# A change to a kernel

A Trainium2 kernel in raw Bass. Each change is traced through the code before it is run; then its result is given, and at the end why.

## The inputs

From the reference program:

~~~python
D_MODEL = 1024
BATCH = 1
SEQ = 256
DEPTH = 1
DEC_BATCH = 8
DEC_SEQ = 4
PAST_LEN = 2048
PAGE_SIZE = 128
HG_HEADS = 4
HG_DK = 128
HG_DV = 128
HG_WIDTH_K = HG_HEADS * HG_DK
HG_WIDTH_V = HG_HEADS * HG_DV
HG_CHUNK = 64
AT_HEADS = 8
AT_DH = 64
AT_WIDTH = AT_HEADS * AT_DH
MOBA_BLOCK = 256
MOBA_TOPK = 3
Q_BLOCK = 128
ROPE_THETA = 10000.0
D_FF = -(-8 * D_MODEL // (3 * 256)) * 256
EPS = 1e-6
IN_SIZES = (HG_WIDTH_K, HG_WIDTH_K, HG_WIDTH_V, HG_WIDTH_V, AT_WIDTH, AT_WIDTH, AT_WIDTH, D_MODEL, D_MODEL)
IN_COLS = sum(IN_SIZES)
kernel_name = "hybrid_hgrn2_moba_decoder_step"
_drawn_inputs = setup_inputs
def setup_inputs(seed: int = 0) -> dict:
    key = jax.random.key(seed)
    ks = jax.random.split(key, 24)
    f32 = jnp.float32
    n_pages = PAST_LEN // PAGE_SIZE
    n_pool = (5 * DEC_BATCH * n_pages + 3) // 4
    def nrm(k, shape, scale):
        return jax.random.normal(k, shape, f32) * scale
    def gain(k, shape):
        return 1.0 + 0.02 * jax.random.normal(k, shape, f32)
    page_table = jax.random.permutation(ks[7], n_pool)[:DEC_BATCH * n_pages].reshape(DEC_BATCH, n_pages).astype(jnp.int32)
    return {
        "x_prompt": nrm(ks[0], (BATCH, SEQ, D_MODEL), 1.0),
        "x_sample": nrm(ks[1], (DEC_BATCH, DEC_SEQ, D_MODEL), 1.0),
        "c_prompt": nrm(ks[2], (BATCH, D_MODEL), 1.0),
        "c_sample": nrm(ks[3], (DEC_BATCH, D_MODEL), 1.0),
        "state_hgrn": nrm(ks[4], (DEPTH, DEC_BATCH, HG_HEADS, HG_DK, HG_DV), 0.5),
        "cache_k": nrm(ks[5], (DEPTH, n_pool, PAGE_SIZE, AT_HEADS, AT_DH), 1.0),
        "cache_v": nrm(ks[6], (DEPTH, n_pool, PAGE_SIZE, AT_HEADS, AT_DH), 1.0),
        "page_table": page_table,
        "hg_lb": nrm(ks[8], (DEPTH + 1, HG_WIDTH_K), 1.0),
        "w_ada": nrm(ks[9], (DEPTH, D_MODEL, 6 * D_MODEL), 0.5 * D_MODEL ** -0.5),
        "b_ada": nrm(ks[10], (DEPTH, 6 * D_MODEL), 0.01),
        "g_pre1": gain(ks[11], (DEPTH, D_MODEL)),
        "g_post1": gain(ks[12], (DEPTH, D_MODEL)),
        "w_in": nrm(ks[13], (DEPTH, D_MODEL, IN_COLS), D_MODEL ** -0.5),
        "g_onorm": gain(ks[14], (DEPTH, HG_DV)),
        "w_proj_a": nrm(ks[15], (DEPTH, HG_WIDTH_V, D_MODEL), HG_WIDTH_V ** -0.5),
        "w_proj_b": nrm(ks[16], (DEPTH, AT_WIDTH, D_MODEL), AT_WIDTH ** -0.5),
        "w_out": nrm(ks[17], (DEPTH, D_MODEL, D_MODEL), D_MODEL ** -0.5),
        "g_pre2": gain(ks[18], (DEPTH, D_MODEL)),
        "g_post2": gain(ks[19], (DEPTH, D_MODEL)),
        "w_gu": nrm(ks[20], (DEPTH, D_MODEL, 2 * D_FF), D_MODEL ** -0.5),
        "w_down": nrm(ks[21], (DEPTH, D_FF, D_MODEL), D_FF ** -0.5),
    }
def setup_inputs(seed=0):
    import zlib
    import numpy as np
    out = dict(_drawn_inputs(seed))
    spreads = {}
    factors = {'g_pre1': 2.971, 'g_post1': 8.0, 'g_onorm': 8.0, 'g_pre2': 22.618, 'g_post2': 31.822}
    for name, (base, spread) in spreads.items():
        noise = np.random.default_rng([zlib.crc32(name.encode()), seed]).standard_normal(out[name].shape)
        drawn = base * np.exp(spread * noise) if base else spread * noise
        out[name] = __import__('jax').numpy.asarray(drawn.astype(out[name].dtype))
    for name, factor in factors.items():
        out[name] = (out[name] * factor).astype(out[name].dtype)
    return out
~~~

## The kernel

This version passes the check below. Parts that the changes do not touch are left out, as marked.

~~~python
from contextlib import ExitStack
import numpy as np
import concourse.bass as bass
from concourse import mybir
F32 = mybir.dt.float32
F32R = mybir.dt.float32r
I32 = mybir.dt.int32
U8 = mybir.dt.uint8
ALU = mybir.AluOpType
ACT = mybir.ActivationFunctionType
AX = mybir.AxisListType.X
P = 128
D = 1024
DT = D // P
TP = 256
NSEQ, TS = 8, 4
TSA = NSEQ * TS
T = TP + TSA
CC = 1 + NSEQ
HH, DK = 4, 128
AH, DH = 8, 64
PAIRS = AH // 2
PAST, PAGE = 2048, 128
NPG = PAST // PAGE
MB = 256
NB = PAST // MB
TOPK = 3
DFF = 2816
EPS = 1e-6
NEG = -1.0e30
INW = 5632
PT_ = INW // P
HQ, HF, HI, HG, AQ, AK, AV, UA, UB = 0, 4, 8, 12, 16, 20, 24, 28, 36
NSLOT = 4
BK = 4
BC = 512
# ... lines 37 to 42 left out
def constants():
# ... lines 44 to 57 left out
    half = DH // 2
# ... lines 59 to 67 left out
    c["causal"] = np.where(p[None, :] <= p[:, None], 0.0, NEG)
    own = np.full((P, NSEQ, TSA), NEG)
    for r in range(32):
        for b in range(NSEQ):
            for k in range(r % TS + 1):
                own[r, b, b * TS + k] = 0
    c["own"] = own.reshape(P, -1)
# ... lines 75 to 81 stand in the diff
    for k, v in c.items():
        at[k] = (n, n + v.shape[1])
        n += v.shape[1]
    return np.concatenate(list(c.values()), 1).astype(np.float32), at
def level_masks():
    s, t = np.arange(P)[:, None], np.arange(P)[None, :]
    lv = [(s // (2 * m) == t // (2 * m)) & (s % (2 * m) < m) & (t % (2 * m) >= m) for m in LEVELS]
    return np.stack(lv + [s == t], 1).astype(np.int32)
def build(nc, inp, out):
# ... lines 91 to 95 left out
    def sb(name, shape, dt=F32, over=None, off=0):
        nonlocal base
        size = int(np.prod(shape[1:])) * (1 if dt == U8 else 4)
        if over is None:
            o = base
            base += (size + 31) // 32 * 32
        else:
            o = place[over][0] + off
            assert off + size <= place[over][1], (name, off + size, place[over])
        place[name] = (o, size)
        return nc.alloc_sbuf_tensor_at(name, shape, dt, offset=o)
    const = sb("const", [P, NCONST])
    def C(name, rows=P):
        a, e = at[name]
        return const[0:rows, a:e]
# ... lines 111 to 119 left out
    stat = sb("stat", [P, 400])
    nmx = sb("nmx", [P, 2, 2])
    den = sb("den", [P, 2, 2])
    vtok = sb("vtok", [P, 3, AH * DH])
    pgt = sb("pgt", [1, NSEQ * NPG], I32)
    ring = sb("ring", [P, NSLOT, BK * BC])
    sb("split_area", [P, 4 * BK * BC])
    sb("proj_area", [P, PT_, T])
    sb("a_area", [P, 2, DT, T])
    sb("s_area", [P, 2, DT, T])
# ... lines 130 to 133 left out
    TB = T * 4
# ... lines 135 to 137 left out
    proj = sb("proj", [P, PT_, T], F32, "proj_area")
# ... lines 139 to 141 left out
    h_hi = sb("h_hi", [P, DT, T], F32R, "a_area")
    h_lo = sb("h_lo", [P, DT, T], F32R, "a_area", DT * TB)
    h32 = sb("h32", [P, DT, T], F32, "s_area")
    sq = sb("sq", [P, DT, T], F32, "s_area", DT * TB)
    arow = sb("arow", [2 * CC, BC], F32, "w_area")
    lvl_i = sb("lvl_i", [P, 8, P], I32, "w_area", BC * 4)
# ... lines 148 to 155 stand in the diff
    hb = sb("hb", [P, HH, T], F32, "split_area", 16384)
    hx = [sb(f"hx{i}", [P, HH, T], F32, "split_area", 16384 + (1 + i) * HH * TB) for i in range(2)]
    D0 = sb("D0", [P, HH, DK], F32, "split_area", 16384 + 3 * HH * TB)
    hkt = sb("hkt", [P, HH, T], F32, "proj_area", AV * TB)
    hktok = sb("hktok", [P, 2, HH, DK], F32, "a_area", 12288)
    hvtok = sb("hvtok", [P, 2, HH, DK], F32, "proj_area", HI * TB)
    hks = sb("hks", [TSA, HH, DK], F32, "proj_area", AV * TB)
    hvs = sb("hvs", [TSA, HH, DK], F32, "proj_area", AV * TB + 2048)
    S0 = sb("S0", [P, NSEQ, HH, DK], F32, "w_area")
    Sfin = sb("Sfin", [P, HH, DK], F32, "s_area", 2 * HH * TB)
    vms = sb("vms", [TSA, NSEQ, DK], F32, "s_area", 2 * HH * TB + 2048)
    om = sb("om", [P, AH, DH], F32, "s_area", 3 * HH * TB)
    pa = sb("pa", [P, 2, 384], F32, "proj_area", HF * TB)
    paT = sb("paT", [P, 384], F32, "proj_area", HF * TB + 3072)
    oa_hi = sb("oa_hi", [P, HH, T], F32R, "s_area")
    oa_lo = sb("oa_lo", [P, HH, T], F32R, "s_area", HH * TB)
    ob_hi = sb("ob_hi", [P, PAIRS, T], F32R, "s_area", 2 * HH * TB)
    ob_lo = sb("ob_lo", [P, PAIRS, T], F32R, "s_area", 3 * HH * TB)
    m_hi = sb("m_hi", [P, DT, T], F32R, "a_area")
    m_lo = sb("m_lo", [P, DT, T], F32R, "a_area", DT * TB)
    f_hi = sb("f_hi", [P, DFF // P, T], F32R, "proj_area")
    f_lo = sb("f_lo", [P, DFF // P, T], F32R, "proj_area", DFF // P * TB)
# ... lines 178 to 182 left out
    ps = nc.alloc_psum_tensor("ps", [P, 8, 512], F32)
    made = {}
    def sem(name):
        if name not in made:
            made[name] = nc.alloc_semaphore(name)
        return made[name]
    def over(ap, axis, n):
        a = ap.unsqueeze(axis)
        shape = list(a.shape)
        shape[axis] = n
        return a.broadcast_to(shape)
    ident, ones, fold = C("ident"), C("ones"), C("fold")
    pools = {k: inp[k] for k in ("cache_k", "cache_v")}
# ... lines 196 to 201 stand in the diff
        A_ORDER += [("ada", 4 + i), ("in", 1 + i)]
    A_ORDER += [("ada", 11), ("in", 8), ("in", 9), ("in", 10)]
    KV_SLOT = [(NA + j) % NSLOT for j in range(4)]
    B0 = NA + 64
    def w_src(name, row, col, rows=BK * P, width=BC):
# ... lines 207 to 215 left out
    with block:
        @block.sync
        def _(sp):
# ... lines 219 to 290 left out
            for half in range(2):
                c = slice(half * 512, half * 512 + 512)
                for tt in (0, 2, 1):
                    sp.wait_ge(sem("y_tok1" if tt == 1 else "y_tok02"), half + 1 if tt == 1 else 2 * half + 1 + tt // 2)
# ... lines 295 to 300 left out
        def _(pool):
# ... lines 302 to 314 left out
            for i, n in enumerate((4, 2, 1)):
                if i:
                    pool.wait_ge(sem("x_folded"), i)
                pool.tensor_tensor(sq[:, 0:n, :], sq[:, 0:n, :], sq[:, n:2 * n, :], ALU.add).then_inc(sem("x_folded"), 1)
            pool.wait_ge(sem("lo_split"), 16)
            for half in range(2):
                pool.wait_ge(sem("hi_split"), 16 + half + 1)
# ... lines 322 to 331 left out
            pool.dma_start(out["v_prompt"][0, 0].rearrange("(t p) h d -> p t (h d)", p=P), vtok[:, 0:2, :]).then_inc(sem("v_stored"), 16)
            pool.dma_start(out["v_sample"][0].rearrange("b t h d -> (b t) (h d)"), vtok[0:TSA, 2, :]).then_inc(sem("v_stored"), 16)
            def queries(b, levels=0):
# ... lines 335 to 346 left out
                ins.then_inc(sem("wq_ready"), 1)
                pool.wait_ge(sem("wq_ready"), b + 1)
# ... lines 349 to 390 left out
            pool.wait_ge(sem("k_stored"), 32)
            h_lower(1)
        @block.scalar
        def _(act):
            step = [0]
            def link(ins):
                step[0] += 1
                ins.then_inc(sem("act_step"), 1)
                act.wait_ge(sem("act_step"), step[0])
# ... lines 400 to 403 left out
            def hi(w, landed, s, count, par, rows=BK):
                act.wait_ge(sem(f"{landed}{s}"), count)
                for half in range(2):
                    if not isinstance(w, int) or w >= 2:
                        act.wait_ge(sem("w_used"), w * 2 + (half - 3))
# ... lines 409 to 417 left out
            def evac_in(g, w):
                for j in range(4):
# ... lines 420 to 423 left out
                    act.activation(proj[:, bass.ds(g * 4 + j, 1), :], ps[:, j:j + 1, 0:T], ACT.Copy).then_inc(sem("tile_out"), 1)
# ... lines 425 to 435 left out
            for g in range(1, 4):
# ... lines 437 to 439 left out
                if g == 2:
                    act.wait_ge(sem("x_sum"), 1)
                    act.wait_ge(sem("const0_landed"), 16)
                    act.activation(rs[:, :], ps[:, 7, 0:T], ACT.Sqrt, scale=1.0 / D, bias=C("eps")).then_inc(sem("root"), 1)
# ... lines 444 to 455 left out
            act.activation(lbt[:, 1:3, :], lbt[:, 1:3, :], ACT.Exp).then_inc(sem("lb_exp"), 1)
# ... lines 457 to 479 left out
            act.activation(vtok[0:TSA, 2, :], ps[0:TSA, 6, :], ACT.Copy).then_inc(sem("v_tok"), 1)
            keys(0, 1)
            act.activation(proj[:, HF:HF + 4, :], proj[:, HF:HF + 4, :], ACT.Sigmoid).then_inc(sem("sig_f"), 1)
# ... lines 483 to 489 left out
            act.dma_start(out["k_prompt"][0, 0].rearrange("(t p) h d -> p t (h d)", p=P), ktok[:, 0:2, :]).then_inc(sem("k_stored"), 16)
            act.dma_start(out["k_sample"][0].rearrange("b t h d -> (b t) (h d)"), ktok[0:TSA, 2, :]).then_inc(sem("k_stored"), 16)
            act.activation(proj[:, UA:UA + 16, :], proj[:, UA:UA + 16, :], ACT.Sigmoid).then_inc(sem("sig_u"), 1)
            act.activation(proj[:, HG:HG + 4, :], proj[:, HG:HG + 4, :], ACT.Silu).then_inc(sem("silu_g"), 1)
            act.wait_ge(sem("f_ready"), 1)
            act.activation(hkt[:, :, :], proj[:, HF:HF + 4, :], ACT.Ln).then_inc(sem("logf"), 1)
            keys(1, 0, 1)
            act.wait_ge(sem("b_ready"), 1)
            act.activation(hqt[:, :, :], hb[:, :, :], ACT.Exp).then_inc(sem("eb"), 1)
            keys(1, 2)
            act.wait_ge(sem("kd_ready"), 1)
            act.activation(hkt[:, :, :], hkt[:, :, :], ACT.Exp).then_inc(sem("ekd"), 1)
            def scores(b):
                act.wait_ge(sem("kt_used"), 4 * (b + 1))
                act.activation(S[:, b, 0:512], ps[:, b % 2, :], ACT.Copy).then_inc(sem("scores_out"), 1)
            def level_exp(li):
                r = TP if LEVELS[li] > 2 else T
                act.wait_ge(sem("lv_diff"), li + 1)
                act.activation(hx[li % 2][:, :, 0:r], hx[li % 2][:, :, 0:r], ACT.Exp).then_inc(sem("lv_exp"), 1)
# ... lines 509 to 518 left out
            act.activation(hvs[:, :, :], ps[0:TSA, 7, :].rearrange("p (h d) -> p h d", h=HH), ACT.Copy).then_inc(sem("h_tok"), 1)
# ... lines 520 to 532 left out
            def value_pages(b, *blocks):
                for j in blocks:
                    if b == 0:
                        act.wait_ge(sem("key_slots"), 4 * NSEQ - 3 + j)
                    else:
# ... lines 538 to 565 stand in the diff
                act.wait_ge(sem("pv_done"), 2 * a + 2)
                act.activation(proj[:, AQ + a, 0:TP], ps[:, 7, 0:TP], ACT.Copy).then_inc(sem("ob_p"), 1)
            for h in range(AH + 1):
                if h == 0:
                    value_pages(3, 3)
                else:
                    value_pages(4 + (h - 1) // 2, 2 * ((h - 1) % 2), 2 * ((h - 1) % 2) + 1)
                if h == 5:
                    act.wait_ge(sem("oa_ready"), HH)
                    act.activation(oa_hi[:, :, :], proj[:, HQ:HQ + 4, :], ACT.Copy).then_inc(sem("oab_hi"), 1)
# ... lines 576 to 589 left out
            def hi_b(w, rows=BK):
                n = w + 64
                s = n % NSLOT
                before = (NA + NSLOT - 1 - s) // NSLOT + (2 if w >= 76 else 0)
                hi(w, "w_landed", s, 16 * (before + (n - (B0 if w < 76 else 76 + 64)) // NSLOT + 1), w % 2, rows)
            act.wait_ge(sem("oa_ready"), HH)
# ... lines 596 to 602 stand in the diff
                act.activation(m_hi[:, 4 * cg:4 * cg + 4, :], proj[:, UA + 4 * cg:UA + 4 * cg + 4, :], ACT.Copy).then_inc(sem("m_hi"), 1)
            def y_evac(cg):
                for j in range(4 * cg, 4 * cg + 4):
# ... lines 606 to 609 left out
                    act.activation(proj[:, j, :], ps[:, j % 4, 0:T], ACT.Copy).then_inc(sem("y1_out"), 1)
            hi_b(47)
            hi_b(48)
            act.wait_ge(sem("state_s"), HH)
            for g in range(4):
                act.dma_start(out["state_s"][0, 2 * g:2 * g + 2].rearrange("b h d e -> d b h e"), S0[:, 2 * g:2 * g + 2]).then_inc(sem("st_stored"), 16)
# ... lines 616 to 627 left out
            act.activation(rs[:, :], ps[:, 4, 0:T], ACT.Sqrt, scale=1.0 / D, bias=C("eps")).then_inc(sem("root"), 1)
# ... lines 629 to 632 left out
            act.activation(rs[:, :], ps[:, 5, 0:T], ACT.Sqrt, scale=1.0 / D, bias=C("eps")).then_inc(sem("root"), 1)
# ... lines 634 to 671 left out
            act.activation(rs[:, :], ps[:, 4, 0:T], ACT.Sqrt, scale=1.0 / D, bias=C("eps")).then_inc(sem("root"), 1)
            for half in range(2):
                act.wait_ge(sem("y_turned"), half + 1)
                act.activation(ytok[:, 0, half * 512:(half + 1) * 512], ps[:, YB[0] + half, :], ACT.Copy).then_inc(sem("y_tok02"), 1)
                act.activation(ytok[0:TSA, 2, half * 512:(half + 1) * 512], ps[0:TSA, YB[2] + half, :], ACT.Copy).then_inc(sem("y_tok02"), 1)
        @block.vector
        def _(dve):
            step = [0]
            def link(ins):
                step[0] += 1
                ins.then_inc(sem("dve_step"), 1)
                dve.wait_ge(sem("dve_step"), step[0])
            def lo(w, s, par, rows=BK):
                for half in range(2):
                    dve.wait_ge(sem("hi_split"), w * 2 + (half + 1))
# ... lines 687 to 690 left out
            def mod_add(g):
                dve.wait_ge(sem("mod_rows_turned"), g + 1)
                dve.tensor_tensor(modT[:, bass.ds(g * 4, 4), :], ps[:, 5, 0:4 * CC].rearrange("p (k c) -> p k c", c=CC),
                                  over(cols[:, bass.ds(g * 4 + R_ADA, 4)], 2, CC), ALU.add).then_inc(sem("mod_ready"), 1)
            def mark(ins):
                step[0] += 1
                ins.then_inc(sem("dve_step"), 1)
                return step[0]
            def need(n):
                dve.wait_ge(sem("dve_step"), n)
# ... lines 701 to 727 left out
            dve.tensor_tensor(sq[:, :, :], xT[:, :, :], xT[:, :, :], ALU.mult).then_inc(sem("x_sq"), 1)
            for g in range(1, 4):
# ... lines 730 to 732 left out
                if g == 2:
                    dve.wait_ge(sem("root"), 1)
                    dve.reciprocal(rs[:, :], rs[:, :]).then_inc(sem("rs_ready"), 1)
# ... lines 736 to 757 left out
            for j, (t0, scale) in enumerate(((AQ, DH ** -0.5), (AK, 1.0))):
# ... lines 759 to 763 left out
                dve.tensor_tensor(x, x, sq[:, 4 * j:4 * j + 4, :], ALU.add).then_inc(sem("roped"), 1)
# ... lines 765 to 781 left out
            dve.tensor_copy(Qrep[:, :, :, :].rearrange("p a s t -> p s a t"), ps[:, 7, :].rearrange("p (s a t) -> p s a t", s=4, a=PAIRS)).then_inc(sem("q_spread"), 1)
            dve.wait_ge(sem("own_scored"), 1)
            link(dve.memset(S[:, :, 512:SW], NEG))
            dve.tensor_tensor(S[0:32, :, 512:SW], ps[0:32, 2, 0:256].rearrange("p (b k) -> p b k", b=NSEQ),
                              C("own", 32).rearrange("p (b k) -> p b k", b=NSEQ), ALU.add).then_inc(sem("own_out"), 1)
            def turn_keys(u):
                dve.wait_ge(sem(f"k_landed{u % 4}"), (u // 4 + 1) * 64)
                if u >= 2:
                    dve.wait_ge(sem("kt_used"), u - 1)
                dve.transpose(KT[:, u % 2, :, :], ring[:, KV_SLOT[u % 4], :].rearrange("p (g n) -> p g n", n=512)).then_inc(sem("key_slots"), 1)
            def st(k, n=NSEQ * NB):
# ... lines 793 to 799 stand in the diff
                dve.wait_ge(sem("scores_out"), b + 1)
                dve.tensor_reduce(gpart[:, b * NB:(b + 1) * NB], cached[:, b], AX, ALU.add).then_inc(sem("gate_parts"), 1)
                dve.tensor_reduce(bmax[:, b * NB:(b + 1) * NB], cached[:, b], AX, ALU.max)
            def keep(gi):
                dve.wait_ge(sem("gram_done"), gi + 1)
                if gi:
                    dve.wait_ge(sem("kept"), gi)
# ... lines 807 to 827 left out
            dve.tensor_scalar(kin, kin, -1.0, 1.0, ALU.mult, ALU.add).then_inc(sem("kin_ready"), 1)
# ... lines 829 to 836 left out
            dve.tensor_tensor(ks, bs[:, :, :, TS - 1:TS].broadcast_to([P, HH, NSEQ, TS]), bs, ALU.subtract).then_inc(sem("kd_ready"), 1)
# ... lines 838 to 844 left out
            dve.tensor_tensor(hqt[:, :, :], hqt[:, :, :], q, ALU.mult).then_inc(sem("qt_ready"), 1)
            turn_keys(5)
            dve.wait_ge(sem("ekd"), 1)
            dve.wait_ge(sem("kin_ready"), 1)
            dve.tensor_tensor(hkt[:, :, :], hkt[:, :, :], kin, ALU.mult).then_inc(sem("kt_ready"), 1)
            turn_keys(6)
# ... lines 851 to 900 stand in the diff
                    dve.wait_ge(sem("o_done"), 1)
                eb = over(stat[:, 332 + NSEQ * h:332 + NSEQ * (h + 1)], 2, DK)
                link(dve.tensor_tensor(S0[:, :, h, :], S0[:, :, h, :], eb, ALU.mult))
                if h == 0:
                    for hh in range(HH):
                        ins = dve.scalar_tensor_tensor(Sfin[:, hh, :], D0[:, hh, :], stat[:, 328 + hh:329 + hh], ps[:, 7, hh * DK:(hh + 1) * DK], ALU.mult, ALU.add)
                    ins.then_inc(sem("state_p"), 1)
                dve.wait_ge(sem("ds_done"), h + 1)
# ... lines 909 to 922 stand in the diff
                    dve.wait_ge(sem("silu_g"), 1)
# ... lines 924 to 935 stand in the diff
                    dve.wait_ge(sem("pa_turned"), h - 1)
                dve.wait_ge(sem("pa_scored"), h + 1)
                dve.tensor_tensor(pa[:, h % 2, 0:P], ps[:, bank, 0:P], C("causal"), ALU.add)
                dve.tensor_copy(pa[:, h % 2, P:2 * P], ps[:, bank, P:2 * P])
                link(dve.tensor_tensor(pa[:, h % 2, 2 * P:3 * P], ps[:, bank, 2 * P:3 * P], C("causal"), ALU.add))
                dve.tensor_reduce(nmx[:, h % 2, 0:1], pa[:, h % 2, 0:P], AX, ALU.max, negate=True)
                dve.tensor_reduce(nmx[:, h % 2, 1:2], pa[:, h % 2, P:3 * P], AX, ALU.max, negate=True).then_inc(sem("pa_masked"), 1)
            def pa_norm(h):
                dve.wait_ge(sem("pa_exp"), h + 1)
# ... lines 945 to 961 stand in the diff
                u = proj[:, (UA, UB)[j] + 4 * cg:(UA, UB)[j] + 4 * cg + 4, :]
                dve.wait_ge(sem("w_used"), 2 * (46 + 2 * cg + j + 1))
                dve.tensor_tensor(u, ps[:, 4 * j:4 * j + 4, 0:T], u, ALU.mult).then_inc(sem("gated"), 1)
            def merge(cg):
                ua, ub = proj[:, UA + 4 * cg:UA + 4 * cg + 4, :], proj[:, UB + 4 * cg:UB + 4 * cg + 4, :]
                dve.wait_ge(sem("gated"), 2 * cg + 2)
                dve.tensor_tensor(ua, ua, ub, ALU.add).then_inc(sem("merged"), 1)
            def m_lower(cg):
                dve.wait_ge(sem("m_hi"), cg + 1)
                dve.tensor_tensor(m_lo[:, 4 * cg:4 * cg + 4, :], proj[:, UA + 4 * cg:UA + 4 * cg + 4, :],
                                  m_hi[:, 4 * cg:4 * cg + 4, :].bitcast(F32), ALU.subtract).then_inc(sem("m_lo"), 1)
            def y1_squares(cg):
# ... lines 974 to 980 stand in the diff
            lo_b(47)
            dve.wait_ge(sem("sig_u"), 1)
# ... lines 983 to 1005 left out
            def product(g, base):
# ... lines 1007 to 1009 left out
                dve.tensor_tensor(fu[:, :, :], ps[:, base + 2:base + 4, 0:T], fa[:, :, :], ALU.mult).then_inc(sem("fu_ready"), 1)
# ... lines 1011 to 1024 left out
            def y2_squares(cg):
                for a, e in ((0, 4),) if cg == 0 else ((4, 5), (5, 6), (6, 7), (7, 8)):
                    dve.wait_ge(sem("y2_out"), e)
                    dve.tensor_tensor(sq[:, a:e, :], y2[:, a:e, :], y2[:, a:e, :], ALU.mult).then_inc(sem("y2_sq"), 1)
# ... lines 1029 to 1043 left out
            for half in range(2):
                dve.wait_ge(sem("y_turned"), half + 1)
                dve.tensor_copy(ytok[:, 1, half * 512:(half + 1) * 512], ps[:, YB[1] + half, :]).then_inc(sem("y_tok1"), 1)
        @block.tensor
        def _(pe):
# ... lines 1049 to 1071 left out
            def dense(w, par, x_hi, x_lo, kts, first, last, done, bank0=0, free=None, rows=BK):
                for half in range(2):
                    pe.wait_ge(sem("lo_split"), w * 2 + (half + 1))
# ... lines 1075 to 1101 left out
            pe.transpose(ps[:, 6, 0:R_ALL], prow[0:R_ALL, :], C("ident", R_ALL)[:, 0:R_ALL]).then_inc(sem("rows_turned"), 1)
# ... lines 1103 to 1160 left out
            def cached_keys(u):
                b, j = u // 4, u % 4
                if j == 0:
                    pe.wait_ge(sem("wq_ready"), b + 1)
                    if b >= 2:
                        pe.wait_ge(sem("scores_out"), b - 1)
                pe.wait_ge(sem("key_slots"), u + 1)
                for c in range(16):
                    ins = pe.matmul(ps[:, b % 2, j * P:(j + 1) * P], Wq[:, b % 2, c * P:(c + 1) * P], KT[:, u % 2, :, c * 32:(c + 1) * 32],
# ... lines 1170 to 1190 stand in the diff
                    for tt in range(3):
                        rows = P if tt < 2 else TSA
                        bank = b0 + tt if tt < 2 else 6 + (b0 // 4)
# ... lines 1194 to 1196 left out
            def gram(gi):
                li = gi - 1
                if gi == 0:
                    pe.wait_ge(sem("h_tok"), 1)
                else:
                    pe.wait_ge(sem("lv_ready"), li + 1)
                if gi >= 2:
                    pe.wait_ge(sem("kept"), gi - 1)
# ... lines 1205 to 1212 left out
            def hgrn_states():
# ... lines 1214 to 1217 left out
                ins.then_inc(sem("d_done"), 1)
            def hgrn_out():
                pe.wait_ge(sem("d0_ready"), 1)
                pe.wait_ge(sem("qt_ready"), 1)
                for h in range(HH):
                    for tt in range(2):
                        dst = ps[:, 4 + tt, h * P:(h + 1) * P]
                        pe.matmul(dst, hvtok[:, tt, h, :], hA[:, tt, h, :], start=True, stop=tt == 0)
                        if tt:
                            pe.matmul(dst, D0[:, h, :], hqt[:, h, P:TP], start=False, stop=True)
            def hgrn_sample_out(h):
                pe.wait_ge(sem("s0_landed"), 64)
                pe.matmul(ps[:, 6, h * TSA:(h + 1) * TSA], hvs[:, h, :], hAs[:, h, :], start=True, stop=False, skip_group_check=True)
                for b in range(NSEQ):
                    c = h * TSA + b * TS
                    ins = pe.matmul(ps[:, 6, c:c + TS], S0[:, b, h, :], hqt[:, h, TP + b * TS:TP + (b + 1) * TS], start=False, stop=b == NSEQ - 1, skip_group_check=True)
                if h == HH - 1:
# ... lines 1235 to 1240 stand in the diff
                    ins = pe.matmul(ps[:, 2 + g, :], hks[:, h, :], vms[:, 4 * g:4 * g + 4, :], start=True, stop=True)
                ins.then_inc(sem("ds_done"), 1)
            def o_sum():
                pe.wait_ge(sem("o_sq"), 1)
                for tt in range(3):
# ... lines 1246 to 1259 stand in the diff
                bank = 4 + h % 2
                if h == 0:
                    pe.wait_ge(sem("o_root"), 1)
                if h >= 2:
                    pe.wait_ge(sem("pa_masked"), h - 1)
                qt, kt = proj[rows, AQ + h // 2, :], proj[rows, AK + h // 2, :]
                pe.matmul(ps[:, bank, 0:P], qt[:, 0:P], kt[:, 0:P], start=True, stop=True)
                pe.matmul(ps[:, bank, P:3 * P], qt[:, P:TP], kt[:, 0:TP], start=True, stop=True).then_inc(sem("pa_scored"), 1)
# ... lines 1268 to 1274 left out
            def pa_values(h):
# ... lines 1276 to 1280 left out
                rows = slice(64 * (h % 2), 64 * (h % 2) + 64)
                v = lambda tt: vtok[:, tt, h * DH:(h + 1) * DH]
                pe.matmul(ps[rows, 7, 0:P], v(0), paT[:, 0:P], start=True, stop=True)
                pe.matmul(ps[rows, 7, P:TP], v(0), paT[:, P:2 * P], start=True, stop=False)
                pe.matmul(ps[rows, 7, P:TP], v(1), paT[:, 2 * P:3 * P], start=False, stop=True).then_inc(sem("pv_done"), 1)
            pe.wait_ge(sem("v_tok"), 1)
# ... lines 1287 to 1307 stand in the diff
                if k < AH:
                    pa_scores(k)
                if 2 <= k <= AH + 1:
                    pa_values(k - 2)
            k = 0
            for b in range(NSEQ):
                for j in range(4):
                    values(b, j)
                    if (b, j) in after:
                        after[b, j]()
# ... lines 1318 to 1333 stand in the diff
            pe.wait_ge(sem("gated"), 3)
            pe.wait_ge(sem("m_lo"), 1)
            def sum_squares(src, which, first, last, bank, done, each=None):
                for i, k in enumerate(which):
# ... lines 1338 to 1410 left out
~~~

## The check

Each version is built for the chip and then run in the instruction-level simulator with its race detector on. The run must end, and the outputs must be finite and agree with the reference within bounds. A version can fail by a data race, a semaphore race, a deadlock, NaN or inf, wrong values, a read of memory that it has not written, or a refusal by the build. The simulator fills memory that was never written with NaN and refuses most reads of bytes that still belong to an earlier tile.

## Change 1, to the kernel above

~~~diff
--- before.py
+++ after.py
@@ -75,7 +75,7 @@
     tie = (np.arange(NB)[None, :] < np.arange(NB)[:, None]).astype(float)
     c["tie"] = np.tile(tie.reshape(1, -1), (P, 1))
     c["ownhead"] = (p[:, None] % 32 // TS == np.arange(AH)[None, :]).astype(float)
-    c["sumheads"] = ((p[:, None] // 32 == np.arange(16)[None, :] // TS) & (p[:, None] % TS == np.arange(16)[None, :] % TS)).astype(float)
+    c["sumrows"] = (p[:, None] % TS == np.arange(TS)[None, :]).astype(float)
     c["seq"] = (p[:, None] // TS == np.arange(NSEQ)[None, :]).astype(float)
     at, n = {}, 0
     c["pad"] = np.zeros((P, -sum(v.shape[1] for v in c.values()) % 8))
@@ -148,8 +148,8 @@
     Qrep = sb("Qrep", [P, PAIRS, 4, TSA], F32, "a_area")
     Qbd = sb("Qbd", [P, PAIRS, NSEQ, 32], F32, "hA")
     ktok = sb("ktok", [P, 3, AH * DH], F32, "a_area", 6144)
-    cmp1 = sb("cmp1", [P, NSEQ, NB, NB], F32, "a_area", 6144)
-    cmp2 = sb("cmp2", [P, NSEQ, NB, NB], F32, "a_area", 8192)
+    cmp1 = sb("cmp1", [P, NSEQ // 2, NB, NB], F32, "split_area", 16384 + HH * TB)
+    cmp2 = sb("cmp2", [P, NSEQ // 2, NB, NB], F32, "split_area", 16384 + HH * TB + 1024)
     S = sb("S", [P, NSEQ, SW], F32, "s_area")
     Wq = sb("Wq", [P, 2, WQ], F32, "w_area")
     Pt = sb("Pt", [P, NSEQ, SW // 32, 32], F32, "a_area")
@@ -196,6 +196,7 @@
     AQK = PAIRS
     NA = 46
     SAMP = slice(TP, T)
+    OB = (0, 1) * 3 + (0, 7)
     YB = (0, 2, 5)
     A_ORDER = [("ada", g) for g in range(4)] + [("in", 0)]
     for i in range(7):
@@ -538,28 +539,31 @@
                         act.wait_ge(sem("value_slots"), 4 * b + j - 3)
                     load_pages(act, "cache_v", b, j, [2], "v_landed")
             value_pages(0, 0)
+            def exponentials(g):
+                act.wait_ge(sem("shift_ready"), g + 1)
+                for b in range(4 * g, 4 * g + 4):
+                    act.wait_ge(sem("s_chosen"), b + 1)
+                    act.activation(S[:, b, :], S[:, b, :], ACT.Exp, bias=stat[:, 304 + b:305 + b], accum_out=stat[:, 320 + b:321 + b]).then_inc(sem("s_exp"), 1)
             act.wait_ge(sem("d_done"), 1)
             act.activation(D0[:, :, :], ps[:, 2, :].rearrange("p (h d) -> p h d", h=HH), ACT.Copy).then_inc(sem("d0_ready"), 1)
             value_pages(0, 1, 2, 3)
+            exponentials(0)
             scores(7)
-            act.wait_ge(sem("shift_ready"), 1)
-            for b in range(NSEQ):
-                act.wait_ge(sem("s_chosen"), b + 1)
-                act.activation(S[:, b, :], S[:, b, :], ACT.Exp, bias=stat[:, 304 + b:305 + b], accum_out=stat[:, 320 + b:321 + b]).then_inc(sem("s_exp"), 1)
-            value_pages(1, 0, 1, 2, 3)
-            value_pages(2, 0, 1, 2)
+            value_pages(1, 0)
+            exponentials(1)
+            value_pages(1, 1, 2, 3)
+            value_pages(2, 0, 1, 2, 3)
             act.wait_ge(sem("o_done"), 1)
             for t in range(2):
                 act.activation(hb[:, :, t * P:(t + 1) * P], ps[:, 4 + t, :].rearrange("p (h d) -> p h d", h=HH), ACT.Copy)
             link(act.activation(hb[:, :, SAMP], ps[:, 6, 0:HH * TSA].rearrange("p (h d) -> p h d", h=HH), ACT.Copy))
             act.activation(hx[0][:, :, :], hb[:, :, :], ACT.Square).then_inc(sem("o_sq"), 1)
-            value_pages(2, 3)
-            value_pages(3, 0)
+            value_pages(3, 0, 1)
             act.wait_ge(sem("o_sum"), 1)
             for t in range(2):
                 act.activation(hx[1][:, :, t * P:(t + 1) * P], ps[:, 4 + t, :].rearrange("p (h d) -> p h d", h=HH), ACT.Sqrt, scale=1.0 / DK, bias=C("eps"))
             act.activation(hx[1][:, :, SAMP], ps[:, 6, 0:HH * TSA].rearrange("p (h d) -> p h d", h=HH), ACT.Sqrt, scale=1.0 / DK, bias=C("eps")).then_inc(sem("o_root"), 1)
-            value_pages(3, 1, 2)
+            value_pages(3, 2)
             act.wait_ge(sem("state_p"), 1)
             act.dma_start(out["state_p"][0, 0].rearrange("h d e -> d h e"), Sfin[:, :, :]).then_inc(sem("st_stored"), 16)
             def pa_pair(a):
@@ -596,7 +600,7 @@
             hi_b(46)
             act.wait_ge(sem("st_stored"), 16)
             act.wait_ge(sem("ob_p"), PAIRS)
-            act.wait_ge(sem("ob_s"), 2)
+            act.wait_ge(sem("ob_s"), NSEQ)
             act.activation(ob_hi[:, :, :], proj[:, AQ:AQ + 4, :], ACT.Copy).then_inc(sem("oab_hi"), 1)
             def m_split(cg):
                 act.wait_ge(sem("merged"), cg + 1)
@@ -793,7 +797,7 @@
                 return stat[:, k:k + n]
             gpart, gate, pen, bmax = st(0), st(64), st(128), st(192)
             rmax, lane4, omax, shift = st(256, 8), st(264, 32), st(296, 8), st(304, 8)
-            rden, total, rrow = st(312, 8), st(320, 8), st(364, 2)
+            rden = st(312, 8)
             bn = "p (b n) -> p b n"
             cached = S[:, :, 0:512].rearrange("p b (n k) -> p b n k", n=NB)
             def block_sums(b):
@@ -851,50 +855,65 @@
             turn_keys(7)
             block_sums(0)
             dve.wait_ge(sem("lvl_ready"), 1)
+            def choose_blocks(g):
+                half = NSEQ // 2
+                c, r8 = slice(g * half * NB, (g + 1) * half * NB), slice(g * half, (g + 1) * half)
+                dve.wait_ge(sem("gate_sum"), g + 1)
+                link(dve.tensor_copy(gate[:, c], ps[:, 3, c]))
+                g3 = gate[:, c].rearrange(bn, b=half)
+                g_m, g_n = over(g3, 2, NB), over(g3, 3, NB)
+                link(dve.tensor_tensor(cmp1[:, :, :, :], g_m, g_n, ALU.is_gt))
+                link(dve.tensor_tensor(cmp2[:, :, :, :], g_m, g_n, ALU.is_equal))
+                link(dve.tensor_tensor(cmp2[:, :, :, :], cmp2[:, :, :, :], over(C("tie").rearrange("p (n m) -> p n m", n=NB), 1, half), ALU.mult))
+                link(dve.tensor_tensor(cmp1[:, :, :, :], cmp1[:, :, :, :], cmp2[:, :, :, :], ALU.add))
+                link(dve.tensor_reduce(pen[:, c].rearrange(bn, b=half), cmp1[:, :, :, :], AX, ALU.add))
+                link(dve.tensor_scalar(pen[:, c], pen[:, c], TOPK - 0.5, NEG, ALU.is_gt, ALU.mult))
+                link(dve.tensor_tensor(bmax[:, c], bmax[:, c], pen[:, c], ALU.add))
+                link(dve.tensor_reduce(rmax[:, r8], bmax[:, c].rearrange(bn, b=half), AX, ALU.max))
+                link(dve.tensor_tensor(rmax[:, r8], rmax[:, r8], omax[:, r8], ALU.max))
+                for a in range(4):
+                    ins = dve.tensor_copy(lane4[0:32, 4 * a:4 * a + 4], rmax[32 * a:32 * a + 32, r8])
+                link(ins)
+                dve.tensor_reduce(rmax[0:32, r8], lane4[0:32, 0:16].rearrange("p (a b) -> p b a", a=4), AX, ALU.max).then_inc(sem("row_max"), 1)
+            def penalise(g):
+                r8 = slice(4 * g, 4 * g + 4)
+                dve.wait_ge(sem("max_spread"), g + 1)
+                dve.tensor_scalar(shift[:, r8], ps[:, 3, 64 + 4 * g:68 + 4 * g], -1.0, None, ALU.mult).then_inc(sem("shift_ready"), 1)
+                for b in range(4 * g, 4 * g + 4):
+                    dve.tensor_tensor(cached[:, b], cached[:, b], over(pen[:, b * NB:(b + 1) * NB], 2, 64), ALU.add).then_inc(sem("s_chosen"), 1)
+            def turn_probs(*which):
+                for b in which:
+                    dve.wait_ge(sem("s_exp"), b + 1)
+                    dve.transpose(Pt[:, b], S[:, b, :].rearrange("p (c n) -> p c n", n=32)).then_inc(sem("probs_ready"), 1)
             for b in range(2, NSEQ):
                 for j in range(4):
-                    turn_keys(4 * b + j)
+                    u = 4 * b + j
+                    turn_keys(u)
                     if j == 1:
                         block_sums(b - 1)
-                    gi = (4 * b + j - 10) // 2
+                    gi = (u - 10) // 2
                     if j % 2 == 0 and 0 <= gi < 8:
                         keep(gi)
+                    if u == 27:
+                        choose_blocks(0)
+                    if u == 31:
+                        penalise(0)
+                        dve.wait_ge(sem("wq_ready"), NSEQ)
+                        dve.wait_ge(sem("k_stored"), 32)
+                        dve.wait_ge(sem("d_done"), 1)
+                        turn_probs(0, 1)
             block_sums(NSEQ - 1)
-            dve.wait_ge(sem("gate_sum"), 1)
-            link(dve.tensor_copy(gate, ps[:, 1, 0:64]))
-            g3 = gate.rearrange(bn, b=NSEQ)
-            g_m, g_n = over(g3, 2, NB), over(g3, 3, NB)
-            dve.wait_ge(sem("k_stored"), 32)
-            link(dve.tensor_tensor(cmp1[:, :, :, :], g_m, g_n, ALU.is_gt))
-            link(dve.tensor_tensor(cmp2[:, :, :, :], g_m, g_n, ALU.is_equal))
-            link(dve.tensor_tensor(cmp2[:, :, :, :], cmp2[:, :, :, :], over(C("tie").rearrange("p (n m) -> p n m", n=NB), 1, NSEQ), ALU.mult))
-            link(dve.tensor_tensor(cmp1[:, :, :, :], cmp1[:, :, :, :], cmp2[:, :, :, :], ALU.add))
-            link(dve.tensor_reduce(pen.rearrange(bn, b=NSEQ), cmp1[:, :, :, :], AX, ALU.add))
-            link(dve.tensor_scalar(pen, pen, TOPK - 0.5, NEG, ALU.is_gt, ALU.mult))
-            link(dve.tensor_tensor(bmax, bmax, pen, ALU.add))
-            link(dve.tensor_reduce(rmax, bmax.rearrange(bn, b=NSEQ), AX, ALU.max))
-            link(dve.tensor_tensor(rmax, rmax, omax, ALU.max))
-            for a in range(4):
-                ins = dve.tensor_copy(lane4[0:32, 8 * a:8 * a + 8], rmax[32 * a:32 * a + 32, :])
-            link(ins)
-            dve.tensor_reduce(rmax[0:32, :], lane4[0:32, :].rearrange("p (a b) -> p b a", a=4), AX, ALU.max).then_inc(sem("row_max"), 1)
-            def choose(b):
-                dve.tensor_tensor(cached[:, b], cached[:, b], over(pen[:, b * NB:(b + 1) * NB], 2, 64), ALU.add).then_inc(sem("s_chosen"), 1)
-            choose(0)
-            choose(1)
-            dve.wait_ge(sem("max_spread"), 1)
-            dve.tensor_scalar(shift, ps[:, 1, 64:72], -1.0, None, ALU.mult).then_inc(sem("shift_ready"), 1)
-            dve.wait_ge(sem("d_done"), 1)
-            for b in range(NSEQ):
-                if b + 2 < NSEQ:
-                    choose(b + 2)
-                dve.wait_ge(sem("s_exp"), b + 1)
-                dve.transpose(Pt[:, b], S[:, b, :].rearrange("p (c n) -> p c n", n=32)).then_inc(sem("probs_ready"), 1)
+            turn_probs(2, 3)
+            def inverse_sums(g):
+                dve.wait_ge(sem("probs_sum"), g + 1)
+                dve.reciprocal(rden[:, 4 * g:4 * g + 4], ps[:, 3, 128 + 4 * g:132 + 4 * g]).then_inc(sem("rden_ready"), 1)
+            choose_blocks(1)
+            inverse_sums(0)
+            penalise(1)
+            turn_probs(4, 5, 6, 7)
             dve.wait_ge(sem("probs_ready"), NSEQ)
             def sample_values(h):
                 dve.tensor_tensor(vms[:, :, :], over(hvs[:, h, :], 1, NSEQ), over(C("seq", TSA), 2, DK), ALU.mult).then_inc(sem("vm_ready"), 1)
-            dve.wait_ge(sem("h_tok"), 1)
-            sample_values(0)
             def sample_state(h):
                 if h == 0:
                     dve.wait_ge(sem("s0_landed"), 64)
@@ -909,14 +928,24 @@
                 dve.tensor_tensor(S0[:, :, h, :], S0[:, :, h, :], ps[:, 2:4, :].rearrange("p t (b e) -> p (t b) e", e=DK), ALU.add).then_inc(sem("state_s"), 1)
                 if h + 1 < HH:
                     sample_values(h + 1)
-            dve.wait_ge(sem("probs_sum"), 1)
-            link(dve.reciprocal(rden, ps[:, 1, 128:136]))
-            for j in range(4):
-                rows = slice(32 * j, 32 * j + 32)
-                ins = dve.tensor_copy(rrow[rows, :], rden[rows, :].rearrange("p (g j) -> p g j", j=4)[:, :, j])
-            ins.then_inc(sem("rden_ready"), 1)
+            def own_heads(b):
+                dve.wait_ge(sem("rden_ready"), b // 4 + 1)
+                dve.wait_ge(sem("v_summed"), b + 1)
+                dve.scalar_tensor_tensor(om[:, :, :], ps[:, b % 2, :].rearrange("p (h d) -> p h d", h=AH), rden[:, b:b + 1],
+                                         over(C("ownhead"), 2, DH), ALU.mult, ALU.mult).then_inc(sem("om_ready"), 1)
+            def sample_out(b):
+                dve.wait_ge(sem("ob_turned"), b + 1)
+                dve.tensor_copy(proj[:, AQ:AQ + 4, TP + TS * b:TP + TS * (b + 1)], ps[:, OB[b], 0:PAIRS * TS].rearrange("p (a t) -> p a t", a=PAIRS)).then_inc(sem("ob_s"), 1)
+            own_heads(0)
+            sample_out(0)
+            inverse_sums(1)
+            dve.wait_ge(sem("h_tok"), 1)
+            sample_values(0)
+            own_heads(1)
             sample_state(0)
+            sample_out(1)
             sample_state(1)
+            own_heads(2)
             def o_normed(h):
                 if h == 0:
                     dve.wait_ge(sem("o_root"), 1)
@@ -924,12 +953,6 @@
                 link(dve.reciprocal(hx[1][:, h, :], hx[1][:, h, :]))
                 link(dve.tensor_tensor(hb[:, h, :], hb[:, h, :], hx[1][:, h, :], ALU.mult))
                 dve.scalar_tensor_tensor(proj[:, HQ + h, :], hb[:, h, :], cols[:, R_ON:R_ON + 1], proj[:, HG + h, :], ALU.mult, ALU.mult).then_inc(sem("oa_ready"), 1)
-            def sample_out(g):
-                dve.wait_ge(sem("v_summed"), g + 1)
-                dve.scalar_tensor_tensor(om[:, :, :], ps[:, g, :].rearrange("p (h d) -> p h d", h=AH), rrow[:, g:g + 1],
-                                         over(C("ownhead"), 2, DH), ALU.mult, ALU.mult).then_inc(sem("om_ready"), 1)
-                dve.wait_ge(sem("ob_turned"), g + 1)
-                dve.tensor_copy(proj[:, AQ:AQ + 4, TP + 16 * g:TP + 16 * g + 16], ps[:, (2, 7)[g], 0:64].rearrange("p (a t) -> p a t", a=PAIRS)).then_inc(sem("ob_s"), 1)
             def pa_mask(h):
                 bank = 4 + h % 2
                 if h >= 2:
@@ -945,17 +968,21 @@
                 link(dve.reciprocal(den[:, h % 2, :], den[:, h % 2, :]))
                 dve.tensor_scalar(pa[:, h % 2, 0:P], pa[:, h % 2, 0:P], den[:, h % 2, 0:1], None, ALU.mult)
                 dve.tensor_scalar(pa[:, h % 2, P:3 * P], pa[:, h % 2, P:3 * P], den[:, h % 2, 1:2], None, ALU.mult).then_inc(sem("pa_ready"), 1)
+            before = {1: lambda: (sample_out(2), sample_state(2)), 2: lambda: own_heads(3), 3: lambda: (sample_out(3), sample_state(3)),
+                      4: lambda: own_heads(4), 5: lambda: sample_out(4), 6: lambda: own_heads(5), 7: lambda: sample_out(5)}
             for h in range(AH):
-                if h in (1, 3):
-                    sample_state(2 + h // 2)
+                if h in before:
+                    before[h]()
                 pa_mask(h)
                 pa_norm(h)
                 if h < HH:
                     o_normed(h)
-                if h == 5:
+                if h == 6:
                     dve.wait_ge(sem("oab_hi"), 1)
                     dve.tensor_tensor(oa_lo[:, :, :], proj[:, HQ:HQ + 4, :], oa_hi[:, :, :].bitcast(F32), ALU.subtract).then_inc(sem("oab_lo"), 1)
-            sample_out(0)
+            own_heads(6)
+            sample_out(6)
+            own_heads(7)
             def lo_b(w, rows=BK):
                 lo(w, (w + 64) % NSLOT, w % 2, rows)
             def gated(cg, j):
@@ -974,7 +1001,7 @@
                 for a, e in ((0, 4),) if cg == 0 else ((4, 5), (5, 6), (6, 7), (7, 8)):
                     dve.wait_ge(sem("y1_out"), e)
                     dve.tensor_tensor(proj[:, 8 + a:8 + e, :], proj[:, a:e, :], proj[:, a:e, :], ALU.mult).then_inc(sem("y1_sq"), 1)
-            sample_out(1)
+            sample_out(7)
             lo_b(46)
             dve.wait_ge(sem("oab_hi"), 2)
             dve.tensor_tensor(ob_lo[:, :, :], proj[:, AQ:AQ + 4, :], ob_hi[:, :, :].bitcast(F32), ALU.subtract).then_inc(sem("oab_lo"), 1)
@@ -1170,21 +1197,20 @@
                                     start=c == 0, stop=c == 15)
                 ins.then_inc(sem("kt_used"), 1)
             def values(b, j):
-                rows = slice(32 * (b % 4), 32 * (b % 4) + 32)
                 if j == 0:
                     pe.wait_ge(sem("probs_ready"), b + 1)
-                    if b == 4:
-                        pe.wait_ge(sem("rden_ready"), 1)
+                    if b < 2:
+                        pe.wait_ge(sem("scores_out"), 7 + b)
+                    else:
+                        pe.wait_ge(sem("ob_s"), b - 1)
                 pe.wait_ge(sem(f"v_landed{j}"), 48 * (b + 1))
                 pe.wait_ge(sem(f"v3_landed{j}"), 16 * (b + 1))
                 for q in range(4):
-                    ins = pe.matmul(ps[rows, b // 4, :], Pt[:, b, 4 * j + q, :], ring[:, KV_SLOT[j], q * 512:(q + 1) * 512],
-                                    start=j + q == 0, stop=False)
+                    ins = pe.matmul(ps[32 * q:32 * q + 32, b % 2, :], Pt[:, b, 4 * j + q, :], ring[:, KV_SLOT[j], q * 512:(q + 1) * 512],
+                                    start=j == 0, stop=j == 3 and q > 0)
                 ins.then_inc(sem("value_slots"), 1)
                 if j == 3:
-                    ins = pe.matmul(ps[rows, b // 4, :], Pt[0:32, b, 16, :], vtok[0:32, 2, :], start=False, stop=True)
-                    if b % 4 == 3:
-                        ins.then_inc(sem("v_summed"), 1)
+                    pe.matmul(ps[0:32, b % 2, :], Pt[0:32, b, 16, :], vtok[0:32, 2, :], start=False, stop=True).then_inc(sem("v_summed"), 1)
             def turn_hgrn():
                 pe.wait_ge(sem("kt_ready"), 1)
                 for x, b0 in ((hkt, 2), (proj[:, HI:HI + 4, :], 4)):
@@ -1235,6 +1261,8 @@
                     ins.then_inc(sem("o_done"), 1)
             def sample_states(h):
                 pe.wait_ge(sem("vm_ready"), h + 1)
+                if h == 0:
+                    pe.wait_ge(sem("rden_ready"), 2)
                 if h >= 1:
                     pe.wait_ge(sem("state_s"), h)
                 for g in range(2):
@@ -1246,14 +1274,12 @@
                     n = P if tt < 2 else TSA
                     ins = pe.matmul(ps[:, 4 + tt, 0:HH * n], ones, hx[0][:, :, tt * P:tt * P + n], start=True, stop=True)
                 ins.then_inc(sem("o_sum"), 1)
-            def sample_out(g):
-                pe.wait_ge(sem("om_ready"), g + 1)
-                if g:
+            def sample_out(b):
+                pe.wait_ge(sem("om_ready"), b + 1)
+                if b == NSEQ - 1:
                     pe.wait_ge(sem("ob_p"), PAIRS)
-                else:
-                    pe.wait_ge(sem("state_s"), HH)
                 for a in range(PAIRS):
-                    ins = pe.matmul(ps[:, (2, 7)[g], a * 16:(a + 1) * 16], om[:, 2 * a:2 * a + 2, :], C("sumheads"), start=True, stop=True)
+                    ins = pe.matmul(ps[:, OB[b], a * TS:(a + 1) * TS], om[:, 2 * a:2 * a + 2, :], C("sumrows"), start=True, stop=True)
                 ins.then_inc(sem("ob_turned"), 1)
             def pa_scores(h):
                 rows = slice(64 * (h % 2), 64 * (h % 2) + 64)
@@ -1287,21 +1313,30 @@
             between = {6: [turn_hgrn], 24: [hgrn_states]}
             for gi in range(8):
                 between[8 + 2 * gi] = [lambda gi=gi: gram(gi)]
+            def gate_sums(g):
+                pe.wait_ge(sem("gate_parts"), 4 * g + 4)
+                c = slice(32 * g, 32 * g + 32)
+                pe.matmul(ps[:, 3, c], fold, stat[:, c], start=True, stop=True).then_inc(sem("gate_sum"), 1)
+            def maxima(g):
+                pe.wait_ge(sem("row_max"), g + 1)
+                pe.matmul(ps[:, 3, 64 + 4 * g:68 + 4 * g], fold[0:32, :], stat[0:32, 256 + 4 * g:260 + 4 * g], start=True, stop=True).then_inc(sem("max_spread"), 1)
+            between[26] = [lambda: gate_sums(0)]
+            between[29] = [lambda: maxima(0)]
             for u in range(4 * NSEQ):
                 cached_keys(u)
                 for step in between.get(u, ()):
                     step()
-            pe.wait_ge(sem("gate_parts"), NSEQ)
-            pe.matmul(ps[:, 1, 0:64], fold, stat[:, 0:64], start=True, stop=True).then_inc(sem("gate_sum"), 1)
-            hgrn_out()
-            pe.wait_ge(sem("row_max"), 1)
-            pe.matmul(ps[:, 1, 64:72], fold[0:32, :], stat[0:32, 256:264], start=True, stop=True).then_inc(sem("max_spread"), 1)
-            after = {(0, 3): lambda: (probs_sum(), hgrn_sample_out(0)), (1, 0): lambda: hgrn_sample_out(1), (1, 1): lambda: hgrn_sample_out(2),
-                     (1, 2): lambda: hgrn_sample_out(3), (1, 3): lambda: sample_states(0), (2, 0): lambda: o_sum(),
-                     (2, 1): lambda: sample_states(1), (3, 1): lambda: sample_states(2), (4, 1): lambda: sample_states(3)}
-            def probs_sum():
-                pe.wait_ge(sem("s_exp"), NSEQ)
-                pe.matmul(ps[:, 1, 128:136], fold, stat[:, 320:328], start=True, stop=True).then_inc(sem("probs_sum"), 1)
+            gate_sums(1)
+            def exp_sums(g):
+                pe.wait_ge(sem("s_exp"), 4 * g + 4)
+                c = slice(320 + 4 * g, 324 + 4 * g)
+                pe.matmul(ps[:, 3, 128 + 4 * g:132 + 4 * g], fold, stat[:, c], start=True, stop=True).then_inc(sem("probs_sum"), 1)
+            after = {(0, 0): lambda: exp_sums(0), (0, 1): lambda: maxima(1), (0, 3): lambda: hgrn_out(),
+                     (1, 0): lambda: hgrn_sample_out(0), (1, 1): lambda: (sample_out(0), hgrn_sample_out(1)),
+                     (1, 2): lambda: (hgrn_sample_out(2), exp_sums(1)), (1, 3): lambda: hgrn_sample_out(3),
+                     (2, 0): lambda: sample_states(0), (2, 1): lambda: (sample_out(1), o_sum()), (2, 2): lambda: sample_states(1),
+                     (3, 1): lambda: (sample_out(2), sample_states(2)), (4, 1): lambda: (sample_out(3), sample_states(3)),
+                     (5, 1): lambda: sample_out(4), (6, 1): lambda: sample_out(5), (7, 1): lambda: sample_out(6)}
             def prompt_step(k):
                 if 1 <= k <= AH:
                     pa_turn(k - 1)
@@ -1318,16 +1353,14 @@
                     if j % 2 == 1 and (b, j) >= (2, 3) and k < AH + 2:
                         prompt_step(k)
                         k += 1
-                    if (b, j) == (6, 3):
-                        sample_out(0)
-            sample_out(1)
+            sample_out(NSEQ - 1)
             for cg in range(2):
                 for j, (x_hi, x_lo) in enumerate(((oa_hi, oa_lo), (ob_hi, ob_lo))):
                     w = 46 + 2 * cg + j
                     if cg == 0:
                         pe.wait_ge(sem("oab_lo"), j + 1)
                         if j:
-                            pe.wait_ge(sem("ob_s"), 2)
+                            pe.wait_ge(sem("ob_s"), NSEQ)
                     else:
                         pe.wait_ge(sem("gated"), 2 * (cg - 1) + j + 1)
                     dense(w, w % 2, x_hi, x_lo, 0, True, True, None, 4 * j)
~~~

### Trace

1. Hunks in order.
- Constants: `sumheads` (16 columns) becomes `sumrows` (4 columns); padding to 8 is recomputed.
- `cmp1`, `cmp2`: halved to 4 sequences (1024 bytes each), moved from `a_area` to `split_area` at 16384 + HH*TB, the place of `hx[0]`.
- `OB = (0,1)*3 + (0,7)`: a bank per sequence.
- Scalar: exponentials in two groups of four; value pages reordered; `ob_s` waits for 8.
- Vector: `choose_blocks`, `penalise`, `turn_probs`, `inverse_sums` per group, bank 3; `own_heads`, `sample_out` per sequence.
- Tensor: `values` uses four quadrants q of bank b%2; gate sums, maxima and exponent sums go to bank 3; new `after` table.

2. Are cmp1/cmp2 free when `choose_blocks(0)` runs at u == 27? They alias `hx[0]`, which level_exp and the gram levels use. `keep(gi)` runs at u = 10, 12, ..., 24 for gi 0 to 7, so keep(7) precedes u=27 on the Vector queue. It waits `gram_done` 8, and gram 7 waits `lv_ready` 7, the products of the last level. LEVELS has seven entries (lvl_i has 8 planes including the diagonal), so li 0 to 6, all consumed by then. The last level li=6 uses hx[0]. Its products are read by PE in gram 7; these reads lie behind `gram_done` 8. The next user of hx[0] is Scalar's Square after `o_done`, which comes after `choose_blocks(1)` through `probs_ready`: PE reaches `hgrn_sample_out(3)` at (1,3), so only `probs_ready` 2 is implied by that count.

3. Question: can Square into hx[0] overtake choose_blocks(1)? `o_done` is raised by hgrn_sample_out(3) at (1,3). Before it on PE, (0,1) runs `maxima(1)`, which waits `row_max` 2, raised by the last instruction of choose_blocks(1); the cmp reads are linked before it. Closed by `pe.wait_ge(sem("row_max"), g + 1)`.

4. Bank 3: who else uses it? turn_hgrn at u=6 writes hkt to b0=2, so banks 2 and 3 plus 6, read out by Scalar before `h_tok`. gram may use banks; its body is left out. hgrn_states at u=24 writes bank 2 (`D0` read from `ps[:, 2, :]`) and bank 7. gate_sums(0) at u=26 writes bank 3. If gram used bank 3, a keep on Vector read it, at the latest keep(7) at u=24; gate_sums waits `gate_parts` 4, raised by block_sums(3). block_sums(b-1) runs at 4b+1, so block_sums(3) stands at u=17, before keep(7) at u=24. PE's cached_keys(26) waits `key_slots` 27, raised by turn_keys(26), behind keep(7) on Vector's queue. keep's reads are in an in-order engine; key_slots counts from a later instruction of it. The Trainium skill says ScalarE and VectorE queues are strict FIFO. The gram banks themselves are left out.

5. Do bank 3's own writers and readers collide? gate_sums(0) write, Vector copy after `gate_sum` 1; maxima(0) follows `row_max` 1, behind that copy. maxima(0) is at u=29; Vector reads `ps[:, 3, 64:68]` in penalise(0) at u=31 after `max_spread` 1. gate_sums(1) follows u=31 on PE: it needs `key_slots` 32 (Vector's turn_keys(31), issued before penalise(0)) and `gate_parts` 8, raised by block_sums(7), after penalise(0) and turn_probs(0, 1). Ordered by Vector's queue. exp_sums(0) at (0,0) writes bank 3 columns 128:132 while Vector may read the bank in choose_blocks(1): `link(dve.tensor_copy(gate[:, c], ps[:, 3, c]))` follows `gate_sum` 2, raised before PE's exp_sums(0).

6. That last pair deserves numbers. PE order: gate_sums(1), values(0,0) and exp_sums(0). values(0,0) waits `probs_ready` 1, `scores_out` 7, pages; exp_sums(0) waits `s_exp` 4. `probs_ready` 1 is raised at u=31. `scores_out` 7 is scores(6). None of these stands behind choose_blocks(1)'s copy. Vector after block_sums(7) does turn_probs(2, 3), waiting `s_exp` 3 and 4, then the copy in choose_blocks(1). So with `s_exp` 4 reached, PE may write bank 3 in exp_sums(0) while Vector transposes Pt[3] and then starts the copy of `ps[:, 3, 32:64]`. The columns differ, 32:64 against 128:132, but the bank and all four quadrants are the same. The Trainium skill's PSUM page says a TensorE write and a VectorE read in one bank × quadrant collide whatever the columns.

7. Does any other wait separate them? The copy waits only `gate_sum` 2; the exp_sums write comes later on PE and waits only `s_exp` 4. Both stand behind `s_exp` 4: PE's matmul, once values(0,0) is done, and Vector's copy after turn_probs(3), which itself waits `s_exp` 4. Can the loading of value pages order it? `v_landed0` 48 and `v3_landed0` 16 do not order the write against Vector's copy. So no semaphore orders the pair in either direction. On byte addresses they are disjoint; as a bank conflict they are unordered.

8. Does the same pattern stand elsewhere? inverse_sums(0) reads `ps[:, 3, 128:132]` after `probs_sum` 1, following choose_blocks(1). maxima(1) at (0,1) writes 72-byte-neighbour columns 68:72 after `row_max` 2, before or during inverse_sums(0): Vector raises `row_max` 2 at the end of choose_blocks(1) and then issues the reciprocal on bank 3, while PE, released by the same semaphore, writes bank 3 in maxima(1). Only `max_spread` 2 follows, in penalise(1). The reciprocal and maxima(1) have no order between them. `exp_sums(1)` at (1,2) follows sample_out(0) at (1,1), which waits `om_ready` 1, behind penalise(1); that one is ordered.

9. Correct the weight of step 6: a nearest-time collision needs overlap or a detector on banks. In step 8 both start from `row_max` 2, so overlap is natural: values(0,1)'s matmuls are probably done and PE sits in `maxima(1)`.

10. Deadlock check. Scalar: exponentials(0) before scores(7); needs `s_chosen` 4 and `shift_ready` 1 from penalise(0) at Vector u=31, which first needs turn_keys(31): `kt_used` 30 and pages. PE's u=29 runs maxima(0) needing `row_max` 1 from u=27; fine. turn_probs(0,1) needs `s_exp` 2 and `wq_ready` 8, independent of u=31's scores. But cached_keys(28) needs `scores_out` 6, issued earlier. value_pages(1, 0) waits `value_slots` 1, from values(0,0), needing `scores_out` 7, already given. exponentials(1) needs penalise(1), after maxima(1) at (0,1); no cycle. Scalar's value_pages(1,1..3) follow exponentials(1), and values(0,1) to values(0,3) themselves wait only for loaded pages.

11. Value banks: values(b) for b≥2 waits `ob_s` b-1, so sample_out(b-2) on Vector is done with bank b%2; PE runs it at (b-1,1), before. Each quadrant has its own start at j=0. Quadrant 0's stop is the own-key matmul; others stop at j=3. `fold`, presumed 32-periodic, gives rden on all partitions. `sumrows` sums rows by p%4 over four quadrants, with ownhead masking; shape [128, 4] fits `om`. sample_out overwrites bank b%2 after own_heads read it, by `om_ready`; b=7 uses bank 7 after `ob_p` 4. sample_states(0) waits `rden_ready` 2, so bank 3 is clear. om reuse: own_heads(1) follows sample_out(0)'s `ob_turned` 1.

12. Weighing: arithmetic, deadlock and aliases close. The bank 3 pairs do not: exp_sums(0) against the gate copy, and maxima(1) against the reciprocal of inverse_sums(0), which are at different columns and unordered. A race detector counting same-bank accesses meets exp_sums(0) first. The forecast is a data race by PSUM bank conflict.

Verdict before the run: it fails with a data race (chance of passing: 30 in 100).

### Result

The version failed with a data race.

~~~text
PsumBankConflict: PSUM bank conflict (core 0): DVE READ(ps) and the earlier PE WRITE(ps) both use PSUM bank 3, partitions 0-31, and nothing orders them: the earlier instruction is PE instruction #2026 and engine DVE is only synchronized with PE instructions through #2021.
Prior Instruction I-5705 :  PE Matmult wait:S[s_exp]>=4 out=[dt.float32@ps_set+1664:[[4096, 128], [1, 4]]] in=[dt.float32@stat_59_set+320:[[400, 128], [1, 4]], dt.float32@const_49_set+266:[[2368, 128], [1, 128]]] start_tensor_calc=True stop_tensor_calc=True tile_size=(128, 128) tile_position=(0, 0)  update:S[probs_sum]++1
Current Instruction I-3572 : DVE TensorCopy wait:S[gate_sum]>=2 out=[dt.float32@stat_59_set+96:[[400, 128], [1, 32]]] in=[dt.float32@ps_set+1568:[[4096, 128], [1, 32]]]  update:S[dve_step]++1
~~~

## Trying a fix

Steps 6 and 7 found this fault: PE #2026 is exp_sums(0), writing ps column 1664 (bank 3, column 128) after `s_exp` 4. DVE I-3572 is choose_blocks(1)'s copy from 1568 (column 32). Step 8's maxima(1) pair needs the same repair: both writes between copy and reciprocal.

~~~diff
--- before.py
+++ after.py
@@ -1332,5 +1332,5 @@
                 c = slice(320 + 4 * g, 324 + 4 * g)
                 pe.matmul(ps[:, 3, 128 + 4 * g:132 + 4 * g], fold, stat[:, c], start=True, stop=True).then_inc(sem("probs_sum"), 1)
-            after = {(0, 0): lambda: exp_sums(0), (0, 1): lambda: maxima(1), (0, 3): lambda: hgrn_out(),
+            after = {(0, 1): lambda: (maxima(1), exp_sums(0)), (0, 3): lambda: hgrn_out(),
                      (1, 0): lambda: hgrn_sample_out(0), (1, 1): lambda: (sample_out(0), hgrn_sample_out(1)),
                      (1, 2): lambda: (hgrn_sample_out(2), exp_sums(1)), (1, 3): lambda: hgrn_sample_out(3),
~~~

maxima(1) waits `row_max` 2, behind the gate copy, so exp_sums(0) after it is ordered too. `probs_sum` 1 then releases inverse_sums(0) only after both writes, and penalise(1) reads later still; exp_sums(1) stays behind `om_ready` 1. The new waits close no cycle, since choose_blocks(1) needs only `s_exp` 4 and `gate_sum` 2. The risk is a hidden fault in the value banks, the later sample steps or the left-out lines. Chance of passing: 76 in 100.

The patched version failed with a data race.

~~~text
RaceCondition: Single-core race (core 0)
WRITE(om_106) without proper synchronization with prior op WRITE(vms_105) which is DVE instruction #280, but this WRITE is only synchronized with DVE instructions through #277.
Prior Instruction I-3623 : DVE TensorTensor wait:S[h_tok]>=1 out=[dt.float32@vms_105_set:[[1024, 32], [1, 1024]]] in=[dt.float32@hvs_102_set:[[512, 32], [0, 8], [1, 128]], dt.float32@const_49_set+2358:[[2368, 32], [1, 8], [0, 128]]] op=AluOpType.mult  update:S[vm_ready]++1
[cut]
~~~

### A second try, on top of the first

The bank 3 fault is gone: the run reaches Vector's value phase, and an overlap that it hid now shows. In `s_area`, with HH * TB = 4608, `vms` spans 11264 to 15360 and `om` 13824 to 15872, so they share 1536 bytes. Change 1 places `sample_values(0)` (DVE #280, writing `vms_105`) directly before `own_heads(1)`, which writes `om`; the message is cut before the current instruction, but this order fits it. Vector is synchronized only through #277 there, and PE reads `vms` later, in sample_states(0) at (2,0). Before the change every `om` write followed `sample_state(3)`. A wait would not save the values, since both tiles are now live together. The repair must separate them: `om` at 15360 starts where `vms` ends and finishes at 17408, inside dead `S`.

~~~diff
--- before.py
+++ after.py
@@ -165,5 +165,5 @@
     Sfin = sb("Sfin", [P, HH, DK], F32, "s_area", 2 * HH * TB)
     vms = sb("vms", [TSA, NSEQ, DK], F32, "s_area", 2 * HH * TB + 2048)
-    om = sb("om", [P, AH, DH], F32, "s_area", 3 * HH * TB)
+    om = sb("om", [P, AH, DH], F32, "s_area", 2 * HH * TB + 6144)
     pa = sb("pa", [P, 2, 384], F32, "proj_area", HF * TB)
     paT = sb("paT", [P, 384], F32, "proj_area", HF * TB + 3072)
~~~

`om` now shares no byte with `vms` or `Sfin`. It lies over S[:, 7] and a little of S[:, 6], both transposed before the `probs_ready` 8 wait, and inside `ob_lo`, written only after `ob_turned` 8. The end, 17408, is below the area's 18432. Each `om` rewrite follows the preceding `ob_turned`. What remains is a further hidden fault in the interleaved state and output steps, or a left-out tile in that place. Chance of passing: 80 in 100.

The patched version passed the check.

The runs bear out both causes, and each patch cures its fault. No run tested step 8's pair alone, and the patched version was not run on a chip. The first gives up overlap: `exp_sums(0)` waits for all of `choose_blocks(1)`, and the reciprocal for `maxima(1)`. "a little of S[:, 6]" is false: `S[:, 7]` starts at 15232, so `om` at 15360 covers only `S[:, 7]`.

## Why change 1 failed

The rule comes from the message and the PSUM page: a TensorE write and a VectorE read may not share a bank × quadrant at once, whatever the columns. Originally the exponentials waited `shift_ready` 1, which followed the single gate copy on Vector, so `s_exp` implied that this copy had finished. Splitting into groups made `s_exp` 4 depend on group 0 only.

The second fault has another rule: two buffers placed on the same bytes may not both hold live values, and a write through one must be ordered after the earlier writes and reads through the other. The message reports two unordered writes. By the page, actual overlap of the bank accesses on a chip raises `PSUM_COLLISION` and mostly gives wrong read data. Whether these two overlap in time is not run.

The trace in hindsight. Steps 6 and 7 decided the first fault and name the reported pair exactly.

Step 12 is false where it says "arithmetic, deadlock and aliases close": the second run found the overlap of `om` with `vms`. `own_heads(1)` would overwrite sequences 5 to 7 of `vms`, and nothing makes it wait for `sample_states(0)`. Step 11 checked `om` only against its own reuse.

Step 2 is false where it puts the Square after `choose_blocks(1)` "through `probs_ready`": counts up to 4 are raised before `choose_blocks(1)`. The order comes from `row_max` 2, as step 3 finds. Step 8's "72-byte-neighbour" is also wrong: columns 68:72 are bytes 272 to 288 of the bank, and the reciprocal's columns start at byte 512.

Step 8's second conflict, `maxima(1)` against the reciprocal, is real by the code, though no message reported it; in the patched version `probs_sum` 1 orders the pair.

Step 11's `fold` was presumed; steps 2 and 4 rest partly on left-out gram lines.

To carry over. When a computation is split into groups that share a PSUM bank, recheck each group's reads and writes against those of the other groups, by bank and quadrant rather than column, since a semaphore that covered the whole batch now covers one group. When a scratch buffer's use moves earlier, compare its byte range with that of every buffer then live in the same area.
